# A change to a kernel

A Trainium2 kernel in Tile for eight cores. Each change is traced through the code before it is run; then its result is given, and at the end why.

## The inputs

From the reference program:

~~~python
D_MODEL = 1024
BATCH = 1
SEQ = 512
DEPTH = 2
CTX_LEN = 256
GRID_W = 64
N_EVEN = (DEPTH + 1) // 2
N_ODD = DEPTH // 2
EPS = 1e-6
RET_HEADS = 4
RET_HEAD_DIM = D_MODEL // 8
RET_W = RET_HEADS * RET_HEAD_DIM
RET_CHUNK = 128
ROPE_BASE = 10000.0
ROPE_PAIRS = (RET_HEAD_DIM // 8, 3 * RET_HEAD_DIM // 16, 3 * RET_HEAD_DIM // 16)
CONV_CH = D_MODEL // 2
CONV_K = 31
EVEN_IN = 4 * RET_W + 2 * CONV_CH
EVEN_MIX = RET_W + CONV_CH
POOL_CH = D_MODEL // 2
POOL_WINDOWS = (2, 4, 8, 16)
POOL_GROUPS = len(POOL_WINDOWS)
POOL_GC = POOL_CH // POOL_GROUPS
SG_CH = D_MODEL // 2
SG_GROUPS = 4
SG_GC = SG_CH // SG_GROUPS
SG_CHUNK = 128
ODD_IN = POOL_CH + 2 * SG_CH
ODD_MIX = POOL_CH + SG_CH
D_FF = ((8 * D_MODEL // 3 + 255) // 256) * 256
kernel_name = 'hybrid_retention_conformer_pool_gmlp_prefix_dit'
_first_inputs = setup_float32
_narrow_inputs = setup_float32
~~~

The reference program's inputs, by name, type and shape, before any split over the cores:

~~~text
x: bfloat16 [1, 512, 1024]
c: bfloat16 [1, 1024]
ctx: bfloat16 [1, 256, 1024]
c_ctx: bfloat16 [1024]
ada_w: bfloat16 [2, 1024, 6144]
ada_b: bfloat16 [2, 6144]
norm_w: bfloat16 [2, 2, 1024]
even_w_in: bfloat16 [1, 1024, 3072]
even_w_out: bfloat16 [1, 1024, 1024]
ret_decay_logit: bfloat16 [1, 2, 4]
conv_dw_w: bfloat16 [1, 31, 512]
conv_ln_w: bfloat16 [1, 512]
conv_ln_b: bfloat16 [1, 512]
odd_w_in: bfloat16 [1, 1024, 1536]
odd_w_out: bfloat16 [1, 1024, 1024]
pool_w: bfloat16 [1, 4, 128, 128]
pool_scale: bfloat16 [1, 512]
sg_ln_w: bfloat16 [1, 512]
sg_ln_b: bfloat16 [1, 512]
sg_w: bfloat16 [1, 4, 128, 128]
sg_b: bfloat16 [1, 4, 128]
ffn_w_gate: bfloat16 [2, 1024, 2816]
ffn_w_up: bfloat16 [2, 1024, 2816]
ffn_w_down: bfloat16 [2, 2816, 1024]
final_norm_w: bfloat16 [1024]
~~~

## The kernel

This version passes the check below. Parts that the changes do not touch are left out, as marked.

~~~python
import numpy as np
import ml_dtypes
import concourse.bass as bass
from concourse import mybir
BF = mybir.dt.bfloat16
F32 = mybir.dt.float32
AF = mybir.ActivationFunctionType
OP = mybir.AluOpType
G = [list(range(8))]
ALL = ("core_a", "core_b", "hbm")
EPS = 1e-6
POOL_WINDOWS = (2, 4, 8, 16)
def input_shard_spec():
    return {
        "ffn_w_gate": (None, None, ALL),
        "ffn_w_up": (None, None, ALL),
        "ffn_w_down": (None, ALL, None),
    }
def _rope_tables():
    l, lc = 512, 256
    pairs = (16, 24, 24)
    t = np.arange(l)
    xs = (np.full(l, float(lc)), (t // 64).astype(np.float64), (t % 64).astype(np.float64))
    cs = (np.arange(lc).astype(np.float64), np.zeros(lc), np.zeros(lc))
    def ang(ps):
        out = []
        for p, n in zip(ps, pairs):
            freq = 10000.0 ** (-np.arange(n) / n)
            out.append(p[:, None] * freq[None, :])
        return np.concatenate(out, axis=1)
# ... lines 31 to 35 left out
def _pool_tables():
    L = 512
    A = np.zeros((4, L, L))
# ... lines 39 to 48 left out
        g, sh = r // 2, r % 2
# ... lines 50 to 54 left out
def kernel(tc, ins, outs):
    nc = tc.nc
    V, A, GP, PE, SP = nc.vector, nc.scalar, nc.gpsimd, nc.tensor, nc.sync
# ... lines 58 to 72 left out
    ET = mybir.EngineType
# ... lines 74 to 79 left out
    ):
        cur = [P]
        def T(shape, dt, name):
            return cur[0].tile(shape, dt, name=name)
        def TP(shape, dt, name):
            return P.tile(shape, dt, name=name)
        pctr = [0]
        def PS(shape, dt=F32, b=None):
            if b is None:
                b = pctr[0] % 7
                pctr[0] += 1
            return PSP.tile(shape, dt, name="ps", tag=f"ps{b}")
        def bank(b=None):
            return PS([128, 512], b=b)
        def dep(i, on):
            tc.add_manual_dep(i.ins, on.ins.name, mybir.DependencyInfo(mybir.DependencyClass.Sync, mybir.DependencyReason.DATA), reason="dma order")
        bulk = []
        depth = [3]
        gate_on = [None]
        def bload(t, src):
            i = SP.dma_start(out=t, in_=src)
            if len(bulk) >= depth[0]:
                dep(i, bulk[-depth[0]])
            if gate_on[0] is not None:
                dep(i, gate_on[0])
                gate_on[0] = None
            bulk.append(i)
            return i
        def act(out, in_, func, **kw):
            return A.activation(out=out, in_=in_, func=func, **kw)
        def tt(out, a, b, op):
            return V.tensor_tensor(out=out, in0=a, in1=b, op=op)
        def ts(out, a, s1, op0, s2=None, op1=None):
            if op1 is None:
                return V.tensor_scalar(out=out, in0=a, scalar1=s1, scalar2=None, op0=op0)
            return V.tensor_scalar(out=out, in0=a, scalar1=s1, scalar2=s2, op0=op0, op1=op1)
        def stt(out, a, s1, b, op0, op1, **kw):
            return V.scalar_tensor_tensor(out=out, in0=a, scalar=s1, in1=b, op0=op0, op1=op1, **kw)
        LNEXP = "natural_log_exp_and_others"
# ... lines 119 to 140 left out
        ones = TP([128, 128], BF, "ones")
# ... lines 142 to 146 left out
        wbank = WPS.tile([128, 512], F32, name="wbank")
        def warm(n):
            for _ in range(n):
                PE.matmul(wbank[:], lhsT=ones[:], rhs=junk[:], start=True, stop=True)
        pid = nc.partition_id()
        hd = pid // 2
        sh = pid % 2
# ... lines 154 to 174 left out
        GP.dma_start(out=cw[0:16, 0, :], in_=cwe)
        GP.dma_start(out=cw[0:15, 1, :], in_=cwo)
        GP.dma_start(out=cw[1:16, 2, :], in_=cwo)
        GP.dma_start(out=cw[0:16, 3, :], in_=cwe)
        GP.dma_start(out=vecB[0:1, :], in_=ins["pool_scale"].rearrange("o (k p) -> (o k) p", p=128)[bass.ds(hd, 1), :])
        GP.dma_start(out=vecB[1:2, :], in_=ins["sg_ln_w"].rearrange("o (k p) -> (o k) p", p=128)[bass.ds(hd, 1), :])
        GP.dma_start(out=vecB[2:6, :], in_=adab[0][bass.ds(pid * 4 + 16, 4), :])
        GP.dma_start(out=vecB[6:12, :], in_=adab[1][bass.ds(pid * 6, 6), :])
        GP.dma_start(out=vecB[12:16, :], in_=ins["conv_ln_w"].rearrange("o (k p) -> (o k) p", p=128))
        GP.dma_start(out=vecB[16:20, :], in_=ins["conv_ln_b"].rearrange("o (k p) -> (o k) p", p=128))
        GP.dma_start(out=vecB[20:28, :], in_=ins["final_norm_w"].rearrange("(k p) -> k p", p=128))
# ... lines 186 to 194 left out
        ewo = T([128, 8, 1024], BF, "ewo")
        ada1 = TP([128, 8, 768], BF, "ada1")
# ... lines 197 to 202 left out
        def loads_tiny():
            SP.dma_start(out=sgbr[:], in_=ins["sg_b"][0][bass.ds(hd, 1), :])
            SP.dma_start(out=sglnb[:], in_=ins["sg_ln_b"][:, bass.ds(hd * 128, 128)])
            SP.dma_start(out=plw[:], in_=ins["pool_w"][0][bass.ds(hd, 1)].rearrange("o c d -> (o c) d"))
            bload(phalo[:], halo_d[bass.ds(pid, 1)].rearrange("o p t -> (o p) t"))
            bload(pown[:], own_d[bass.ds(pid, 1)].rearrange("o p b t -> (o p) b t"))
        def loads_1():
            bload(wab[:, :, 0:64], ewi[:, :, bass.ds(pid * 64 + 2048, 64)])
            bload(wab[:, :, 64:128], ewi[:, :, bass.ds(pid * 64 + 2560, 64)])
            bload(wk[:], ewi[:, :, bass.ds(hd * 128 + 512, 128)])
            bload(wq[:], ewi[:, :, bass.ds(hd * 128, 128)])
            bload(xt[:, 4:6, :], ins["ctx"][0].rearrange("(i p) d -> p i d", p=128))
            bload(wgg[:], ewi[:, :, bass.ds(hd * 128 + 1536, 128)])
            bload(wv[:], ewi[:, :, bass.ds(hd * 128 + 1024, 128)])
            bload(ktab[:], ktab_d[:])
            bload(xo[:], ins["x"][0][bass.ds(pid * 64, 64), :])
            depth[0] = 2
            for hf in range(2):
                bload(ada0b[:, 4 * hf:4 * hf + 4], adak[0][:, 4 * hf:4 * hf + 4, bass.ds(pid * 512 + 2048, 512)])
            ewok = ins["even_w_out"][0].rearrange("(k p) n -> p k n", p=128)
            for k in (4, 6, 0, 2):
                bload(ewo[:, k:k + 2, :], ewok[:, k:k + 2, :])
        def loads_1b(a, b):
            for k in range(a, b, 2):
                bload(ada1[:, k:k + 2], adak[1][:, k:k + 2, bass.ds(pid * 768, 768)])
        def load_sgw():
            SP.dma_start(out=sgw[:], in_=ins["sg_w"][0][bass.ds(hd, 1)].rearrange("o q p -> (o q) p"))
        def load_ffn(i):
            wg_ = P.tile([128, 8, 352], BF, name=f"fwg{i}", tag="fwg")
            wu_ = P.tile([128, 8, 352], BF, name=f"fwu{i}", tag="fwu")
            wd_ = P.tile([128, 3, 1024], BF, name=f"fwd{i}", tag="fwd")
            for hf in range(2):
                for w_, nm in ((wg_, "ffn_w_gate"), (wu_, "ffn_w_up")):
                    bload(w_[:, 4 * hf:4 * hf + 4], ins[nm][i].rearrange("(k p) n -> p k n", p=128)[:, 4 * hf:4 * hf + 4])
            return wg_, wu_, wd_
        def load_down(i, wd_):
            bload(wd_[:, 0:2, :], ins["ffn_w_down"][i][0:256, :].rearrange("(k p) n -> p k n", p=128))
            bload(wd_[0:96, 2, :], ins["ffn_w_down"][i][256:352, :])
        def sigm(t, w):
            act(t, t, AF.Exp, scale=-1.0)
            act(t, t, AF.Ln, bias=w)
            act(t, t, AF.Exp, scale=-1.0)
# ... lines 245 to 249 left out
        V.tensor_copy(out=cs[:], in_=cps[:])
        ts(ce[:], cs[:], -80.0, OP.max)
        act(ce[:], ce[:], AF.Exp, scale=-1.0)
        tt(i2[:], ident[:, 0:64], ident[:, 64:128], OP.add)
        ts(ce[:], ce[:], 1.0, OP.add)
        V.reciprocal(out=ce[:], in_=ce[:])
# ... lines 256 to 260 left out
        vA = TP([128, 34], F32, "vA")
# ... lines 262 to 265 left out
        def sq_act(i):
            act(sqj[:], xt[:, i, :], AF.Square, accum_out=ssq[:, i:i + 1])
        def sq_dve(i):
            stt(sqv[:], xt[:, i, :], 1.0, xt[:, i, :], OP.mult, OP.mult, accum_out=ssq[:, i:i + 1])
        def rst_of(i):
            act(rst[:, i:i + 2], ssq[:, i:i + 2], AF.Ln, scale=1.0 / 1024, bias=epst[:])
            act(rst[:, i:i + 2], rst[:, i:i + 2], AF.Exp, scale=-0.5)
        def xnorm(i):
            ts(xn[:, i, :], xt[:, i, :], rst[:, i:i + 1], OP.mult)
# ... lines 275 to 294 left out
        tt(lgo[:, 0:1], nlg[:, 0:1], basec[:], OP.mult)
        stt(lgo[:, 1:2], basec[:], 1.0, lg[:, 1:2], OP.add, OP.mult)
        stt(lgo[:, 3:4], basec[:], -511.0, nlg[:, 1:2], OP.add, OP.mult)
        act(c1[:], It[:, 256:896], AF.Exp, scale=lg[:, 0:1], bias=lgo[:, 2:3])
        V.tensor_copy(out=vA[:], in_=vAp[:])
        mps = PS([128, 2, 2], b=2)
        for j in range(2):
            for k in range(8):
                PE.matmul(mps[:, j, :], lhsT=ada0a[:, k, 128 * j:128 * j + 128], rhs=scT[:, k, :], start=(k == 0), stop=(k == 7))
        xnorm(0)
        xnorm(1)
        modAs = T([128, 2, 2], F32, "modAs")
        tt(modAs[:], mps[:], vA[:, 32:34].unsqueeze(2).to_broadcast([128, 2, 2]), OP.add)
        modA = T([128, 8, 2, 2], F32, "modA")
        loads_1()
        ffn0 = load_ffn(0)
        with tc.collective(replica_groups=G, shared_outs=[modA[:]], sems=1) as cc:
            inc = cc.remote_dma_broadcast_einops(modA[:], modAs[:], remote_sem=cc.sems[0], repeat="R p j v -> S p R j v")
            cc.wait_inc(cc.sems[0], inc, acquire=[modA[:]])
        tpb = [PS([128, 2, 512], BF, b=3 + j) for j in range(4)]
        def xT(k, i):
            PE.transpose(tpb[k // 2][:, k % 2, 128 * i:128 * i + 128], xn[:, i, 128 * k:128 * k + 128], ident)
# ... lines 317 to 322 left out
        act(c2[:], It[:, 256:896], AF.Exp, scale=nlg[:, 1:2], bias=lgo[:, 3:4])
        GP.tensor_tensor(out=Dc[:], in0=c1[:], in1=c2[:], op=OP.add)
        xnorm(2)
        xnorm(3)
# ... lines 327 to 359 left out
        def hqv(k):
            return hq[:, k, :, bass.ds(sh, 1), :].rearrange("p S o i -> p S (o i)")
        def v32(t):
            return t.rearrange("p (S i) -> p S i", i=32)
# ... lines 364 to 408 left out
        def qtv(a):
            return ktv[:, a, :, bass.ds(sh, 1), :].rearrange("p S o i -> p S (o i)")
# ... lines 411 to 422 left out
        with tc.collective(replica_groups=G, shared_outs=[crecv[:]], sems=1) as cc:
            inc = cc.remote_dma_broadcast_einops(crecv[:], csend[:].rearrange("p (S t) -> p S t", t=32), remote_sem=cc.sems[0], rearrange="R p S t -> S p R t")
            cc.wait_inc(cc.sems[0], inc, acquire=[crecv[:]])
        for k in range(8):
            if k % 2 == 0:
# ... lines 428 to 430 left out
        def dview(j):
            src, s0 = (Ds, 384 - 128 * j) if j < 4 else (Dc, 128 - 128 * (j - 4))
            return src[:, s0:s0 + 512].rearrange("p (s u) -> p s u", u=64)[:, :, 0:32]
        vsb = T([128, 6, 128], BF, "vsb")
        ssb = T([128, 6, 256], BF, "ssb")
        def vmm(hf):
            vp_ = PS([128, 3, 128], b=5 if hf == 0 else 0)
            for i in range(3):
                for k in range(8):
                    c0 = (3 * hf + i) * 128
                    PE.matmul(vp_[:, i, :], lhsT=hT[:, k, c0:c0 + 128], rhs=wv[:, k, :], start=(k == 0), stop=(k == 7))
            return vp_
        def score(jj, b):
            sp_ = PS([128, 2, 256], b=b)
            for u in range(2):
                j = 2 * jj + u
                PE.matmul(sp_[:, u, :], lhsT=kro[:, 128 * j:128 * j + 128], rhs=qro[:], start=True, stop=True)
            return sp_
        def smul(jj, sp_):
            for u in range(2):
                j = 2 * jj + u
                tt(v32(ssb[:, j, :]), v32(sp_[:, u, :]), dview(j), OP.mult)
# ... lines 453 to 468 left out
        act(cmu[:], cst[:], AF.Copy, scale=1.0 / 512)
        tt(kro[:, 512:768], kro[:, 512:768], krs[:, 512:768], OP.add)
        vp1 = vmm(1)
        FB = [(0, 128), (128, 128), (256, 96)]
        def ffn_bias(l, wts, Bv):
            wg_, wu_, wd_ = wts
            bb = T([128, 8], BF, f"bb{l}")
            bs = TP([128, 6], F32, f"bs{l}")
            def prep():
                V.tensor_copy(out=bb[:], in_=Bv)
            def run():
                bps = PS([128, 6], b=2)
                for f, (f0, fn) in enumerate(FB):
                    for u, w in enumerate((wg_, wu_)):
                        for k in range(8):
                            PE.matmul(bps[0:fn, 2 * f + u:2 * f + u + 1], lhsT=w[:, k, f0:f0 + fn], rhs=bb[:, k:k + 1], start=(k == 0), stop=(k == 7))
                def fin():
                    V.tensor_copy(out=bs[:, 0:4], in_=bps[:, 0:4])
                    V.tensor_copy(out=bs[0:96, 4:6], in_=bps[0:96, 4:6])
                return fin
            return bs, prep, run
        cce = T([128, 8, 32], F32, "cce")
        tt(cce[:], crecv[:], cmu[:].unsqueeze(1).to_broadcast([128, 8, 32]), OP.subtract)
        csq = T([128, 8, 32], BF, "csq")
        act(csq[:], cce[:], AF.Square)
# ... lines 494 to 504 left out
        vB = TP([128, 28], F32, "vB")
        def mods_mm(name, w, nb, p_, ks, open_=False):
            for k in ks:
                for j in range(nb):
                    PE.matmul(p_[:, j:j + 1], lhsT=w[:, k, 128 * j:128 * j + 128], rhs=scT[:, k, 0:1], start=(k == 0 and j == 0), stop=(k == 7 and j == nb - 1), skip_group_check=True)
        def mods_add(name, p_, nb, vrow):
            s_ = T([128, nb], F32, name + "s")
            tt(s_[:], p_[:], vB[:, vrow:vrow + nb], OP.add)
            return s_
        def mods_ag(name, s_, nb):
            d_ = TP([128, 8, nb], F32, name)
            with tc.collective(replica_groups=G, shared_outs=[d_[:]], sems=1) as cc:
                inc = cc.remote_dma_broadcast_einops(d_[:], s_[:], remote_sem=cc.sems[0], repeat="R p j -> S p R j")
                cc.wait_inc(cc.sems[0], inc, acquire=[d_[:]])
            return d_[:].rearrange("p r j -> p (r j)")
        smul(2, s2_)
# ... lines 521 to 532 left out
        mB = mods_ag("modB", sB, 4)
# ... lines 534 to 539 left out
        for c in (0, 1):
            ts(csc[:, c, :], cpk[:, c, :], vB[:, 12 + c:13 + c], OP.mult, vB[:, 16 + c:17 + c], OP.add)
        y2 = PS([128, 256], b=1)
        PE.matmul(y2[:], lhsT=ones[:], rhs=ysq[:], start=True, stop=True)
        yg = T([128, 256], F32, "yg")
        tt(yg[:], yps[:], gsl[:], OP.mult)
        ts(csg[:], csc[:], -40.0, OP.max)
        yr = T([128, 256], F32, "yr")
        act(yr[:], y2[:], AF.Ln, scale=1.0 / 128, bias=epst[:])
        act(csg[:], csg[:], AF.Exp, scale=-1.0)
        act(yr[:], yr[:], AF.Exp, scale=-0.5)
        rsend = T([128, 8, 32], BF, "rsend")
        ri = tt(rsend[:].rearrange("p S i -> p (S i)"), yg[:], yr[:], OP.mult)
        gate_on[0] = ri
        loads_1b(0, 6)
        def proj_first(w, rhs, ks, bks):
            ops_ = [PS([128, 4, 64], b=b) for b in bks]
            for n, k in enumerate(ks):
                for d in range(8):
                    PE.matmul(ops_[d // 4][:, d % 4, :], lhsT=w[:, k, 128 * d:128 * d + 128], rhs=rhs[:, k, :], start=(n == 0 and d % 4 == 0), stop=False, skip_group_check=True)
            return ops_
        mixT = T([128, 8, 64], BF, "mixT")
        rrecv = T([128, 8, 32], BF, "rrecv")
        with tc.collective(replica_groups=G, shared_outs=[rrecv[:]], sems=1) as cc:
            inc = cc.remote_dma_broadcast_einops(rrecv[:], rsend[:], remote_sem=cc.sems[0], rearrange="R p S t -> S p R t")
            cc.wait_inc(cc.sems[0], inc, acquire=[rrecv[:]])
        rrv = rrecv[:].rearrange("p (h s) i -> p h (s i)", s=2)
        act(csg[:], csg[:], AF.Ln, bias=onet[:])
        act(csg[:], csg[:], AF.Exp, scale=-1.0)
        tt(mixT[:, 4:8, :], csc[:], csg[:], OP.mult)
        xops = PS([128, 8, 64], BF, b=3)
        for k in range(8):
            PE.transpose(xops[:, k, :], xo[:, 128 * k:128 * k + 128], ident[0:64, 0:64])
        bs0, prep0, run0 = ffn_bias(0, ffn0, mB[:, 8:16])
        prep0()
        warm(2)
        x0 = TP([128, 8, 64], F32, "x0")
        act(x0[:], xops[:], AF.Copy)
        ops0 = proj_first(ewo, mixT, (4, 5, 6, 7), (0, 1))
        V.tensor_copy(out=mixT[:, 0:4, :], in_=rrv)
        def scale_vec(name, sc, nw):
            a = T([128, 8], F32, name)
            ts(a[:], sc, 1.0, OP.add)
            tt(a[:], a[:], nw, OP.mult)
            return a
        def bc(v, n, w=64):
            return v.unsqueeze(2).to_broadcast([128, n, w])
        def norm_begin(name, b):
            return PS([128, 65], b=b), P.tile([128, 8, 64], BF, name=name + "sq", tag="nsq")
        def norm_mm(st):
            for k in range(8):
                PE.matmul(st[0][:, 0:64], lhsT=ones[:], rhs=st[1][:, k, :], start=(k == 0), stop=(k == 7))
        def proj_second(name, ops_, w, rhs, ks, gate, xin, Av, b):
            x1 = TP([128, 8, 64], F32, name)
            xA = P.tile([128, 8, 64], BF, name=name + "A", tag="xA")
            st = norm_begin(name, b)
            for hh in range(2):
                for d in range(4 * hh, 4 * hh + 4):
                    for n, k in enumerate(ks):
                        PE.matmul(ops_[hh][:, d % 4, :], lhsT=w[:, k, 128 * d:128 * d + 128], rhs=rhs[:, k, :], start=False, stop=(n == 3 and d % 4 == 3), skip_group_check=True)
            for a, b in ((0, 2), (2, 8)):
                for d in range(a, b):
                    stt(x1[:, d, :], ops_[d // 4][:, d % 4, :], gate[:, d:d + 1], xin[:, d, :], OP.mult, OP.add)
                tt(xA[:, a:b, :], x1[:, a:b, :], bc(Av[:, a:b], b - a), OP.mult)
                act(st[1][:, a:b, :], x1[:, a:b, :], AF.Square)
            return x1, xA, st
        def ffn(l, hall, rall, bs, gate, wts, early, mid, inner, iouts, nsem):
            wg_, wu_, wd_ = wts
            rv = rall[:].rearrange("p r t -> p (r t)")
            if early is not None:
                early()
            warm(1)
            banks = [[bank(2 * f + u) for u in range(2)] for f in range(3)]
            for q, (ka, kb) in enumerate(((0, 2), (2, 4), (4, 8))):
                if q == 2 and mid is not None:
                    mid()
                for f, (f0, fn) in enumerate(FB):
                    for u, w in enumerate((wg_, wu_)):
                        for k in range(ka, kb):
                            PE.matmul(banks[f][u][0:fn, :], lhsT=w[:, k, f0:f0 + fn], rhs=hall[:, k].rearrange("p r t -> p (r t)"), start=(k == 0), stop=(k == 7))
            hid = cur[0].tile([128, 3, 512], BF, name=f"hid{l}", tag="hid")
            sl = cur[0].tile([128, 3, 512], BF, name=f"sl{l}", tag="sl")
            g1 = cur[0].tile([128, 3, 512], F32, name=f"g1{l}", tag="g1")
            u1 = cur[0].tile([128, 3, 512], F32, name=f"u1{l}", tag="u1")
            for f, (f0, fn) in enumerate(FB):
                tt(g1[0:fn, f, :], banks[f][0][0:fn, :], rv[0:fn], OP.mult)
                act(sl[0:fn, f, :], g1[0:fn, f, :], AF.Silu, bias=bs[0:fn, 2 * f:2 * f + 1])
                tt(u1[0:fn, f, :], banks[f][1][0:fn, :], rv[0:fn], OP.mult)
                stt(hid[0:fn, f, :], u1[0:fn, f, :], bs[0:fn, 2 * f + 1:2 * f + 2], sl[0:fn, f, :], OP.add, OP.mult)
            A.preload_act_table_set(LNEXP)
            rss = cur[0].tile([128, 8, 512], BF, name=f"rss{l}", tag="rss")
            PIECES = [(0, 2), (2, 4), (4, 6), (6, 7), (7, 8)]
            rsr = [cur[0].tile([128, 8, b - a, 64], BF, name=f"rsr{l}_{a}", tag=f"rsr{a}") for a, b in PIECES]
            dn = {}
            def d01(ds_):
                for d in ds_:
                    dn[d] = bank(d if d < 6 else d - 6)
                    for f in range(2):
                        PE.matmul(dn[d][:], lhsT=wd_[:, f, 128 * d:128 * d + 128], rhs=hid[:, f, :], start=(f == 0), stop=False)
            d01(range(0, 4))
            with tc.collective(replica_groups=G, shared_outs=[r[:] for r in rsr] + iouts, sems=5 + nsem) as cc:
                for pc, (a, b) in enumerate(PIECES):
                    if pc > 1:
                        d01(range(a, b))
                    for d in range(a, b):
                        PE.matmul(dn[d][:], lhsT=wd_[0:96, 2, 128 * d:128 * d + 128], rhs=hid[0:96, 2, :], start=False, stop=True)
                    if b - a == 2:
                        act(rss[:, a, :], dn[a][:], AF.Copy, scale=gate[:, a:a + 1])
                        li = ts(rss[:, a + 1, :], dn[a + 1][:], gate[:, a + 1:a + 2], OP.mult)
                    elif a % 2 == 0:
                        act(rss[:, a, :], dn[a][:], AF.Copy, scale=gate[:, a:a + 1])
                    else:
                        li = ts(rss[:, a, :], dn[a][:], gate[:, a:a + 1], OP.mult)
                    inc = cc.remote_dma_broadcast_einops(rsr[pc][:], rss[:, a:b].rearrange("p d (S t) -> p d S t", t=64), remote_sem=cc.sems[pc], rearrange="R p d S t -> S p R d t")
                    cc.wait_inc(cc.sems[pc], inc, acquire=[rsr[pc][:]])
                inner(cc, PIECES, rsr, li)
        A01 = scale_vec("A01", mB[:, 16:24], vA[:, 8:16])
        x1, xA, st = proj_second("x1", ops0, ewo, mixT, (0, 1, 2, 3), mB[:, 0:8], x0, A01, 6)
        hall0 = TP([128, 8, 8, 64], BF, "hall")
        rall0 = TP([128, 8, 64], F32, "rall")
        rs0 = TP([128, 64], F32, "rs")
        def entry(xA, st, hall, rall, rs):
            warm(2)
            norm_mm(st)
            act(rs[:], st[0][:, 0:64], AF.Ln, scale=1.0 / 1024, bias=epst[:])
            ri_ = act(rs[:], rs[:], AF.Exp, scale=-0.5)
            A.preload_act_table_set("silu_and_others")
            with tc.collective(replica_groups=G, shared_outs=[hall[:], rall[:]], sems=3) as cc:
                for q, (a, b) in enumerate(((0, 2), (2, 8))):
                    inc = cc.remote_dma_broadcast_einops(hall[:, a:b], xA[:, a:b, :], remote_sem=cc.sems[q], repeat="R p k t -> S p k R t")
                    cc.wait_inc(cc.sems[q], inc, acquire=[hall[:, a:b]])
                inc = cc.remote_dma_broadcast_einops(rall[:], rs[:], remote_sem=cc.sems[2], repeat="R p t -> S p R t")
                cc.wait_inc(cc.sems[2], inc, acquire=[rall[:]])
            return ri_
        ri_ = entry(xA, st, hall0, rall0, rs0)
        fin0 = run0()
        pC = PS([128, 6], b=6)
        fin0()
        epool.__exit__(None, None, None)
        lpool = tc.sbuf_pool(name="late", bufs=1, reuse_waits="tile")
        cur[0] = lpool.__enter__()
        owi = T([128, 8, 3, 128], BF, "owi")
        owo = T([128, 8, 1024], BF, "owo")
        owik = ins["odd_w_in"][0].rearrange("(k p) n -> p k n", p=128)
        owok = ins["odd_w_out"][0].rearrange("(k p) n -> p k n", p=128)
        def loads_2():
            for j, jj in enumerate((0, 2, 1)):
                bload(owi[:, :, j, :], owik[:, :, bass.ds(hd * 128 + 512 * jj, 128)])
        def loads_3():
            for k in (0, 2, 4, 6):
                bload(owo[:, k:k + 2, :], owok[:, k:k + 2, :])
        bbm = T([128, 8], BF, "bbm")
        bbw = T([128, 8, 128], BF, "bbw")
        A10 = T([128, 8], F32, "A10")
        A11 = T([128, 8], F32, "A11")
        x1A = T([128, 8, 64], F32, "x1A")
        mC = TP([128, 8, 6], F32, "modC")[:].rearrange("p r j -> p (r j)")
        wT = TP([128, 128], BF, "wT")
        mixs = TP([128, 2, 8, 64], BF, "mixs")
        GP.memset(mixs[:], 0.0)
        def mid0():
            mods_mm("modC", ada1, 6, pC, range(0, 8))
            sC = mods_add("modC", pC, 6, 6)
            mCt = mC.rearrange("p (r j) -> p r j", j=6)
            with tc.collective(replica_groups=G, shared_outs=[mCt], sems=1) as cc:
                inc = cc.remote_dma_broadcast_einops(mCt, sC[:], remote_sem=cc.sems[0], repeat="R p j -> S p R j")
                cc.wait_inc(cc.sems[0], inc, acquire=[mCt])
            GP.tensor_copy(out=bbm[:], in_=mC[:, 0:8])
            GP.tensor_copy(out=bbw[:], in_=mC[:, 0:8].unsqueeze(2).to_broadcast([128, 8, 128]))
            for a_, i_, v_ in ((A10, 8, 16), (A11, 32, 24)):
                GP.tensor_scalar(out=a_[:], in0=mC[:, i_:i_ + 8], scalar1=1.0, scalar2=None, op0=OP.add)
                GP.tensor_tensor(out=a_[:], in0=a_[:], in1=vA[:, v_:v_ + 8], op=OP.mult)
            GP.tensor_tensor(out=x1A[:], in0=x1[:], in1=bc(A10, 8), op=OP.mult)
        gate_on[0] = ri_
        depth[0] = 3
        loads_1b(6, 8)
        load_down(0, ffn0[2])
        load_sgw()
        loads_2()
        loads_tiny()
        loads_3()
        x2 = TP([128, 8, 64], F32, "x2")
        h1 = P.tile([128, 8, 64], BF, name="h1", tag="xA")
        nsq2 = T([128, 8, 2, 64], BF, "nsq2")
        rsx = T([128, 65], F32, "rsx")
        rsl = T([128, 65], F32, "rsl")
        rsall = T([128, 8, 65], F32, "rsall")
        bib = T([128, 257], F32, "bib")
        rws = T([1, 128], BF, "rws")
        tm = {}
        uw = T([128, 2, 128], F32, "uw")
        utt = T([128, 2, 128], F32, "utt")
        vst = T([128, 8, 2, 6], F32, "vst")
        rmix = T([128, 2, 8, 64], BF, "rmix")
        mix1 = T([128, 8, 64], BF, "mix1")
        rsT = T([128, 3], F32, "rsT")
        vt = T([128, 2, 128], F32, "vt")
# ... lines 737 to 741 left out
        uT = T([128, 2, 128], F32, "uT")
# ... lines 743 to 745 left out
        vc = T([128, 2, 128], BF, "vc")
        fout = {}
        def inner0(cc, PCS, rsr, li):
            st = PS([128, 65], b=6)
            pre = PS([128, 512], b=5)
            sem = 5
            wtp = PS([128, 128], BF, b=2)
            for pc, (a, b) in enumerate(PCS):
                sb_ = PS([128, b - a, 64], b=(3, 4, 0, 1, 3)[pc])
                for r in range(8):
                    PE.matmul(sb_[:], lhsT=ident, rhs=rsr[pc][:, r], start=(r == 0), stop=(r == 7))
                if pc == 2:
                    for k in range(4):
                        PE.matmul(pre[:, 0:256], lhsT=bbw[:, k, :], rhs=owi[:, k, 0:2, :], start=(k == 0), stop=False)
                if pc == 4:
                    for k in range(4, 8):
                        PE.matmul(pre[:, 0:256], lhsT=bbw[:, k, :], rhs=owi[:, k, 0:2, :], start=False, stop=(k == 7))
                    for k in range(8):
                        PE.matmul(pre[:, 256:257], lhsT=owi[:, k, 2, :], rhs=bbm[:, k:k + 1], start=(k == 0), stop=(k == 7))
                    PE.matmul(pre[0:1, 384:512], lhsT=ones[:, 0:1], rhs=wT[:], start=True, stop=True)
                if pc == 0:
                    PE.transpose(wtp[:], sgw[:], ident)
                for d in range(a, b):
                    stt(h1[:, d, :], sb_[:, d - a, :], A10[:, d:d + 1], x1A[:, d, :], OP.mult, OP.add)
                inc = cc.remote_dma_broadcast_einops(hall0[:, a:b], h1[:, a:b, :], remote_sem=cc.sems[sem], repeat="R p k t -> S p k R t")
                cc.wait_inc(cc.sems[sem], inc, acquire=[hall0[:, a:b]])
                sem += 1
                tt(x2[:, a:b, :], sb_[:], x1[:, a:b, :], OP.add)
                act(nsq2[:, a:b], x2[:, a:b, :].unsqueeze(2).to_broadcast([128, b - a, 2, 64]), AF.Square)
                if pc == 0:
                    act(wT[:], wtp[:], AF.Copy)
            tm["t"] = PS([128, 256], b=0), PS([128, 256], b=1)
            tm["u"] = PS([128, 256], b=4)
            tm["h"] = PS([128, 128], b=3)
            tok = hall0[:].rearrange("p k r t -> p k (r t)")
            def inp(pc):
                a, b = PCS[pc]
                for k in range(a, b):
                    f, l_ = (k == 0), (k == 7)
                    for blk in range(2):
                        PE.matmul(tm["t"][blk][:], lhsT=tok[:, k, bass.ds(sh * 256 + 128 * blk, 128)], rhs=owi[:, k, 0:2, :], start=f, stop=l_)
                    PE.matmul(tm["u"][:], lhsT=owi[:, k, 2, :], rhs=tok[:, k, bass.ds(sh * 256, 256)], start=f, stop=l_)
                    PE.matmul(tm["h"][:], lhsT=tok[:, k, bass.ds(256 - sh * 128, 128)], rhs=owi[:, k, 0, :], start=f, stop=l_)
# ... lines 789 to 798 left out
            inc = cc.remote_dma_broadcast_einops(rsall[:], rsx[:], remote_sem=cc.sems[sem], repeat="R p f -> S p R f")
            cc.wait_inc(cc.sems[sem], inc, acquire=[rsall[:]])
            sem += 1
            for pc in range(5):
# ... lines 803 to 807 left out
            def rst_copy(c, n, b0):
                for e in range(2):
                    V.tensor_copy(out=rsT[64 * e:64 * e + 64, c:c + n], in_=rsv[64 * e:64 * e + 64, bass.ds(b0, n), e])
            rst_copy(0, 2, sh * 2)
            for b in range(2):
                stt(vt[:, b, :], tm["t"][b][:, 128:256], rsT[:, b:b + 1], bib[:, 128:256], OP.mult, OP.add)
            for b in range(2):
                act(vg[:, b, :], vt[:, b, :], AF.Gelu)
            tt(us[:].rearrange("p (r t) -> p r t", t=64), tm["u"][:].rearrange("p (r t) -> p r t", t=64), rsall[:, bass.ds(sh * 4, 4), 0:64], OP.mult)
            act(uT[:].rearrange("p b t -> p (b t)"), us[:], AF.Gelu, bias=bib[:, 256:257])
            for b in range(2):
                bi_ = V.bn_stats(out=bst[:, b, :], in_=vg[:, b, :])
            inc = cc.remote_dma_broadcast_einops(vst[:], bst[:], remote_sem=cc.sems[sem], repeat="R p b c -> S p R b c")
            cc.wait_inc(cc.sems[sem], inc, acquire=[vst[:]])
            sem += 1
            gate_on[0] = bi_
            fout["f"] = load_ffn(1)
            for b in range(2):
                stt(pcs[:, b, :], tm["t"][b][:, 0:128], rsT[:, b:b + 1], bib[:, 0:128], OP.mult, OP.add)
            rst_copy(2, 1, 2 - sh)
            stt(pch[:], tm["h"][:], rsT[:, 2:3], bib[:, 0:128], OP.mult, OP.add)
            warm(4)
            mp = PS([128, 256], b=5)
            PE.matmul(mp[:], lhsT=pcs[:, 0, :], rhs=pown[:, 0, :], start=True, stop=False)
            PE.matmul(mp[:], lhsT=pcs[:, 1, :], rhs=pown[:, 1, :], start=False, stop=False)
            PE.matmul(mp[:], lhsT=pch[:], rhs=phalo[:], start=False, stop=True)
            A.preload_act_table_set(LNEXP)
            tt(utt[:], uT[:], tps[:].unsqueeze(1).to_broadcast([128, 2, 128]), OP.mult)
            ts(uw[:], uT[:], vB[:, 1:2], OP.mult)
            vsv = vst[:].rearrange("p (g s) b c -> p s g b c", s=2)
            for b in range(2):
                V.bn_aggr(out=bag[:, b, :], in_=vsv[:, bass.ds(sh, 1), :, b, :].rearrange("p o g c -> p (o g) c"))
            act(vrs[:], bag[:, :, 1], AF.Ln, bias=epst[:])
            act(vrs[:], vrs[:], AF.Exp, scale=-0.5)
            V.tensor_copy(out=ms[:], in_=mp[:])
            pp2 = PS([128, 256], b=3)
            PE.matmul(pp2[:], lhsT=plw[:], rhs=ms[:], start=True, stop=True)
            for b in range(2):
                ts(vc[:, b, :], vg[:, b, :], bag[:, b, 0:1], OP.subtract, vrs[:, b:b + 1], OP.mult)
            act(mixs[:, 0, bass.ds(sh * 4, 4), :], pp2[:].rearrange("p (r t) -> p r t", t=64), AF.Copy, scale=vB[:, 0:1])
            inc = cc.remote_dma_broadcast_einops(rmix[:, 0], mixs[:, 0], remote_sem=cc.sems[sem], rearrange="R p S t -> S p R t")
            cc.wait_inc(cc.sems[sem], inc, acquire=[rmix[:, 0]])
            sem += 1
            warm(4)
            gp_ = PS([128, 2, 128], b=4)
            for b in range(2):
                PE.matmul(gp_[:, b, :], lhsT=vc[:, b, :], rhs=wT[:], start=True, stop=True)
            tt(uw[:], gp_[:], uw[:], OP.mult)
            tt(mixs[:, 1, bass.ds(sh * 4, 4), :], uw[:].rearrange("p b (e t) -> p (b e) t", t=64), utt[:].rearrange("p b (e t) -> p (b e) t", t=64), OP.add)
            inc = cc.remote_dma_broadcast_einops(rmix[:, 1], mixs[:, 1], remote_sem=cc.sems[sem], rearrange="R p S t -> S p R t")
            cc.wait_inc(cc.sems[sem], inc, acquire=[rmix[:, 1]])
            rmv = rmix[:].rearrange("p j (g s) t -> p j g s t", s=2)
            V.tensor_copy(out=mix1[:, 0:4, :], in_=rmv[:, 0, :, bass.ds(ph, 1), :].rearrange("p g o t -> p g (o t)"))
            warm(4)
            fout["o"] = proj_first(owo, mix1, (0, 1, 2, 3), (0, 1))
            V.tensor_copy(out=mix1[:, 4:8, :], in_=rmv[:, 1, :, bass.ds(ph, 1), :].rearrange("p g o t -> p g (o t)"))
        ffn(0, hall0, rall0, bs0, mB[:, 24:32], ffn0, None, mid0, inner0, [hall0[:], rsall[:], vst[:], rmix[:]], 9)
        ffn1 = fout["f"]
        ops1 = fout["o"]
        bs1, prep1, run1 = ffn_bias(1, ffn1, mC[:, 24:32])
        prep1()
        x3, xA, st = proj_second("x3", ops1, owo, mix1, (4, 5, 6, 7), mC[:, 16:24], x2, A11, 6)
        fwv = T([128, 8], F32, "fwv")
        def early1():
            V.tensor_copy(out=fwv[:], in_=vB[:, 20:28])
        gate_on[0] = entry(xA, st, hall0, rall0, rs0)
        load_down(1, ffn1[2])
        run1()()
        x4 = T([128, 8, 64], F32, "x4")
        yw = T([128, 8, 64], BF, "yw")
        sq4 = T([128, 8, 64], BF, "sq4")
        ys = T([64, 2, 512], BF, "ys")
        yall = T([64, 2, 8, 512], BF, "yall")
        def inner1(cc, PCS, rsr, li):
            rst4 = PS([64, 1], b=6)
            ytp = [PS([64, 512], BF, b=b) for b in (4, 5)]
            def ysum(pc):
                a, b = PCS[pc]
                sb_ = PS([128, b - a, 64], b=(2, 3)[pc % 2])
                for r in range(8):
                    PE.matmul(sb_[:], lhsT=ident, rhs=rsr[pc][:, r], start=(r == 0), stop=(r == 7))
                tt(x4[:, a:b, :], sb_[:], x3[:, a:b, :], OP.add)
                act(sq4[:, a:b, :], x4[:, a:b, :], AF.Square)
                tt(yw[:, a:b, :], x4[:, a:b, :], bc(fwv[:, a:b], b - a), OP.mult)
            def ytr(pc):
                a, b = PCS[pc]
                for d in range(a, b):
                    PE.matmul(rst4[:], lhsT=sq4[:, d, :], rhs=ones[:, 0:1], start=(d == 0), stop=(d == 7))
                for d in range(a, b):
                    PE.transpose(ytp[d // 4][:, 128 * (d % 4):128 * (d % 4) + 128], yw[:, d, :], ident)
# ... lines 898 to 909 left out
            act(fr[:], fr[:], AF.Exp, scale=-0.5)
            act(ys[:, 0, :], ytp[0][:], AF.Copy, scale=fr[:])
            ts(ys[:, 1, :], ytp[1][:], fr[:], OP.mult)
            for q in range(2):
                inc = cc.remote_dma_broadcast_einops(yall[:, q], ys[:, q, :], remote_sem=cc.sems[5 + q], repeat="R p f -> S p R f")
                cc.wait_inc(cc.sems[5 + q], inc, acquire=[yall[:, q]])
        ffn(1, hall0, rall0, bs1, mC[:, 40:48], ffn1, early1, None, inner1, [yall[:]], 2)
        for q in range(2):
            SP.dma_start(out=out[0].rearrange("(r p) d -> p r d", p=64)[:, :, 512 * q:512 * q + 512], in_=yall[:, q])
        lpool.__exit__(None, None, None)
~~~

## The check

Each version is built for the chip and then run in the instruction-level simulator with its race detector on. The run must end, and the outputs must be finite and agree with the reference within bounds. A version can fail by a data race, a semaphore race, a deadlock, NaN or inf, wrong values, a read of memory that it has not written, or a refusal by the build. The simulator fills memory that was never written with NaN and refuses most reads of bytes that still belong to an earlier tile. Tile gives a tile its slot at its first write; tiles of one tag take their slots in the order in which the code first writes them, while other ready work may be reordered; a deadlock over slots is found when the kernel is built. The race detector takes semaphore waits and drains, with what follows from them, as order. Queue order serves between TensorE's matmuls and transposes, except in the row-tile case below; on another engine it does not order a compute instruction's write after an earlier compute instruction's read, whatever the distance. It also counts as data races, when nothing orders them, two engines on one PSUM bank and 32-partition quadrant, reads included; two matmuls from different row tiles of one tiling mode into one bank and quadrant; and two Pool instructions in which different Q7 cores both read or both write the same 16 partitions, the cores being counted from each operand's start partition. A wait on an engine's compute instruction covers its earlier compute instructions. Most reads of SBUF or PSUM bytes last written under another tensor's name are refused, padding included.

## Change 1, to the kernel above

~~~diff
--- before.py
+++ after.py
@@ -227,14 +227,14 @@
                 bload(ada1[:, k:k + 2], adak[1][:, k:k + 2, bass.ds(pid * 768, 768)])
         def load_sgw():
             SP.dma_start(out=sgw[:], in_=ins["sg_w"][0][bass.ds(hd, 1)].rearrange("o q p -> (o q) p"))
-        def load_ffn(i):
+        def alloc_ffn(i):
             wg_ = P.tile([128, 8, 352], BF, name=f"fwg{i}", tag="fwg")
             wu_ = P.tile([128, 8, 352], BF, name=f"fwu{i}", tag="fwu")
             wd_ = P.tile([128, 3, 1024], BF, name=f"fwd{i}", tag="fwd")
-            for hf in range(2):
-                for w_, nm in ((wg_, "ffn_w_gate"), (wu_, "ffn_w_up")):
-                    bload(w_[:, 4 * hf:4 * hf + 4], ins[nm][i].rearrange("(k p) n -> p k n", p=128)[:, 4 * hf:4 * hf + 4])
             return wg_, wu_, wd_
+        def load_ffn(i, wts, hf):
+            for w_, nm in zip(wts, ("ffn_w_gate", "ffn_w_up")):
+                bload(w_[:, 4 * hf:4 * hf + 4], ins[nm][i].rearrange("(k p) n -> p k n", p=128)[:, 4 * hf:4 * hf + 4])
         def load_down(i, wd_):
             bload(wd_[:, 0:2, :], ins["ffn_w_down"][i][0:256, :].rearrange("(k p) n -> p k n", p=128))
             bload(wd_[0:96, 2, :], ins["ffn_w_down"][i][256:352, :])
@@ -307,7 +307,7 @@
         tt(modAs[:], mps[:], vA[:, 32:34].unsqueeze(2).to_broadcast([128, 2, 2]), OP.add)
         modA = T([128, 8, 2, 2], F32, "modA")
         loads_1()
-        ffn0 = load_ffn(0)
+        loads_1b(0, 8)
         with tc.collective(replica_groups=G, shared_outs=[modA[:]], sems=1) as cc:
             inc = cc.remote_dma_broadcast_einops(modA[:], modAs[:], remote_sem=cc.sems[0], repeat="R p j v -> S p R j v")
             cc.wait_inc(cc.sems[0], inc, acquire=[modA[:]])
@@ -477,7 +477,7 @@
             def prep():
                 V.tensor_copy(out=bb[:], in_=Bv)
             def run():
-                bps = PS([128, 6], b=2)
+                bps = PS([128, 6], b=6)
                 for f, (f0, fn) in enumerate(FB):
                     for u, w in enumerate((wg_, wu_)):
                         for k in range(8):
@@ -551,7 +551,8 @@
         rsend = T([128, 8, 32], BF, "rsend")
         ri = tt(rsend[:].rearrange("p S i -> p (S i)"), yg[:], yr[:], OP.mult)
         gate_on[0] = ri
-        loads_1b(0, 6)
+        ffn0 = alloc_ffn(0)
+        load_ffn(0, ffn0, 0)
         def proj_first(w, rhs, ks, bks):
             ops_ = [PS([128, 4, 64], b=b) for b in bks]
             for n, k in enumerate(ks):
@@ -572,6 +573,8 @@
             PE.transpose(xops[:, k, :], xo[:, 128 * k:128 * k + 128], ident[0:64, 0:64])
         bs0, prep0, run0 = ffn_bias(0, ffn0, mB[:, 8:16])
         prep0()
+        pC = PS([128, 6], b=5)
+        mods_mm("modC", ada1, 6, pC, range(0, 6))
         warm(2)
         x0 = TP([128, 8, 64], F32, "x0")
         act(x0[:], xops[:], AF.Copy)
@@ -600,9 +603,9 @@
             for a, b in ((0, 2), (2, 8)):
                 for d in range(a, b):
                     stt(x1[:, d, :], ops_[d // 4][:, d % 4, :], gate[:, d:d + 1], xin[:, d, :], OP.mult, OP.add)
-                tt(xA[:, a:b, :], x1[:, a:b, :], bc(Av[:, a:b], b - a), OP.mult)
+                xi = tt(xA[:, a:b, :], x1[:, a:b, :], bc(Av[:, a:b], b - a), OP.mult)
                 act(st[1][:, a:b, :], x1[:, a:b, :], AF.Square)
-            return x1, xA, st
+            return x1, xA, st, xi
         def ffn(l, hall, rall, bs, gate, wts, early, mid, inner, iouts, nsem):
             wg_, wu_, wd_ = wts
             rv = rall[:].rearrange("p r t -> p (r t)")
@@ -612,11 +615,12 @@
             banks = [[bank(2 * f + u) for u in range(2)] for f in range(3)]
             for q, (ka, kb) in enumerate(((0, 2), (2, 4), (4, 8))):
                 if q == 2 and mid is not None:
-                    mid()
+                    fin = mid()
                 for f, (f0, fn) in enumerate(FB):
                     for u, w in enumerate((wg_, wu_)):
                         for k in range(ka, kb):
                             PE.matmul(banks[f][u][0:fn, :], lhsT=w[:, k, f0:f0 + fn], rhs=hall[:, k].rearrange("p r t -> p (r t)"), start=(k == 0), stop=(k == 7))
+            fin()
             hid = cur[0].tile([128, 3, 512], BF, name=f"hid{l}", tag="hid")
             sl = cur[0].tile([128, 3, 512], BF, name=f"sl{l}", tag="sl")
             g1 = cur[0].tile([128, 3, 512], F32, name=f"g1{l}", tag="g1")
@@ -654,7 +658,7 @@
                     cc.wait_inc(cc.sems[pc], inc, acquire=[rsr[pc][:]])
                 inner(cc, PIECES, rsr, li)
         A01 = scale_vec("A01", mB[:, 16:24], vA[:, 8:16])
-        x1, xA, st = proj_second("x1", ops0, ewo, mixT, (0, 1, 2, 3), mB[:, 0:8], x0, A01, 6)
+        x1, xA, st, xi = proj_second("x1", ops0, ewo, mixT, (0, 1, 2, 3), mB[:, 0:8], x0, A01, 6)
         hall0 = TP([128, 8, 8, 64], BF, "hall")
         rall0 = TP([128, 8, 64], F32, "rall")
         rs0 = TP([128, 64], F32, "rs")
@@ -672,9 +676,9 @@
                 cc.wait_inc(cc.sems[2], inc, acquire=[rall[:]])
             return ri_
         ri_ = entry(xA, st, hall0, rall0, rs0)
-        fin0 = run0()
-        pC = PS([128, 6], b=6)
-        fin0()
+        mods_mm("modC", ada1, 6, pC, range(6, 8))
+        sC = mods_add("modC", pC, 6, 6)
+        mC = mods_ag("modC", sC, 6)
         epool.__exit__(None, None, None)
         lpool = tc.sbuf_pool(name="late", bufs=1, reuse_waits="tile")
         cur[0] = lpool.__enter__()
@@ -689,35 +693,30 @@
             for k in (0, 2, 4, 6):
                 bload(owo[:, k:k + 2, :], owok[:, k:k + 2, :])
         bbm = T([128, 8], BF, "bbm")
-        bbw = T([128, 8, 128], BF, "bbw")
+        bp = T([128, 384], F32, "bp")
+        bp16 = T([128, 384], BF, "bp16")
         A10 = T([128, 8], F32, "A10")
         A11 = T([128, 8], F32, "A11")
         x1A = T([128, 8, 64], F32, "x1A")
-        mC = TP([128, 8, 6], F32, "modC")[:].rearrange("p r j -> p (r j)")
         wT = TP([128, 128], BF, "wT")
         mixs = TP([128, 2, 8, 64], BF, "mixs")
         GP.memset(mixs[:], 0.0)
-        def mid0():
-            mods_mm("modC", ada1, 6, pC, range(0, 8))
-            sC = mods_add("modC", pC, 6, 6)
-            mCt = mC.rearrange("p (r j) -> p r j", j=6)
-            with tc.collective(replica_groups=G, shared_outs=[mCt], sems=1) as cc:
-                inc = cc.remote_dma_broadcast_einops(mCt, sC[:], remote_sem=cc.sems[0], repeat="R p j -> S p R j")
-                cc.wait_inc(cc.sems[0], inc, acquire=[mCt])
-            GP.tensor_copy(out=bbm[:], in_=mC[:, 0:8])
-            GP.tensor_copy(out=bbw[:], in_=mC[:, 0:8].unsqueeze(2).to_broadcast([128, 8, 128]))
-            for a_, i_, v_ in ((A10, 8, 16), (A11, 32, 24)):
-                GP.tensor_scalar(out=a_[:], in0=mC[:, i_:i_ + 8], scalar1=1.0, scalar2=None, op0=OP.add)
-                GP.tensor_tensor(out=a_[:], in0=a_[:], in1=vA[:, v_:v_ + 8], op=OP.mult)
-            GP.tensor_tensor(out=x1A[:], in0=x1[:], in1=bc(A10, 8), op=OP.mult)
-        gate_on[0] = ri_
+        for a_, i_, v_ in ((A10, 8, 16), (A11, 32, 24)):
+            GP.tensor_scalar(out=a_[:], in0=mC[:, i_:i_ + 8], scalar1=1.0, scalar2=None, op0=OP.add)
+            GP.tensor_tensor(out=a_[:], in0=a_[:], in1=vA[:, v_:v_ + 8], op=OP.mult)
+        GP.tensor_tensor(out=x1A[:], in0=x1[:], in1=bc(A10, 8), op=OP.mult)
+        gate_on[0] = xi
+        load_ffn(0, ffn0, 1)
         depth[0] = 3
-        loads_1b(6, 8)
         load_down(0, ffn0[2])
         load_sgw()
         loads_2()
         loads_tiny()
         loads_3()
+        wk_ = [owi[:, k].rearrange("p j f -> p (j f)") for k in range(8)]
+        GP.tensor_scalar(out=bp[:], in0=wk_[0], scalar1=mC[:, 0:1], scalar2=None, op0=OP.mult)
+        for k in range(1, 8):
+            GP.scalar_tensor_tensor(out=bp[:] if k < 7 else bp16[:], in0=wk_[k], scalar=mC[:, k:k + 1], in1=bp[:], op0=OP.mult, op1=OP.add)
         x2 = TP([128, 8, 64], F32, "x2")
         h1 = P.tile([128, 8, 64], BF, name="h1", tag="xA")
         nsq2 = T([128, 8, 2, 64], BF, "nsq2")
@@ -755,13 +754,8 @@
                 for r in range(8):
                     PE.matmul(sb_[:], lhsT=ident, rhs=rsr[pc][:, r], start=(r == 0), stop=(r == 7))
                 if pc == 2:
-                    for k in range(4):
-                        PE.matmul(pre[:, 0:256], lhsT=bbw[:, k, :], rhs=owi[:, k, 0:2, :], start=(k == 0), stop=False)
-                if pc == 4:
-                    for k in range(4, 8):
-                        PE.matmul(pre[:, 0:256], lhsT=bbw[:, k, :], rhs=owi[:, k, 0:2, :], start=False, stop=(k == 7))
-                    for k in range(8):
-                        PE.matmul(pre[:, 256:257], lhsT=owi[:, k, 2, :], rhs=bbm[:, k:k + 1], start=(k == 0), stop=(k == 7))
+                    PE.matmul(pre[:, 0:256], lhsT=ones[:], rhs=bp16[:, 0:256], start=True, stop=True)
+                    PE.matmul(pre[:, 256:257], lhsT=bp16[:, 256:384], rhs=ones[:, 0:1], start=True, stop=True)
                     PE.matmul(pre[0:1, 384:512], lhsT=ones[:, 0:1], rhs=wT[:], start=True, stop=True)
                 if pc == 0:
                     PE.transpose(wtp[:], sgw[:], ident)
@@ -821,7 +815,8 @@
             cc.wait_inc(cc.sems[sem], inc, acquire=[vst[:]])
             sem += 1
             gate_on[0] = bi_
-            fout["f"] = load_ffn(1)
+            fout["f"] = alloc_ffn(1)
+            load_ffn(1, fout["f"], 0)
             for b in range(2):
                 stt(pcs[:, b, :], tm["t"][b][:, 0:128], rsT[:, b:b + 1], bib[:, 0:128], OP.mult, OP.add)
             rst_copy(2, 1, 2 - sh)
@@ -832,47 +827,47 @@
             PE.matmul(mp[:], lhsT=pcs[:, 1, :], rhs=pown[:, 1, :], start=False, stop=False)
             PE.matmul(mp[:], lhsT=pch[:], rhs=phalo[:], start=False, stop=True)
             A.preload_act_table_set(LNEXP)
-            tt(utt[:], uT[:], tps[:].unsqueeze(1).to_broadcast([128, 2, 128]), OP.mult)
-            ts(uw[:], uT[:], vB[:, 1:2], OP.mult)
             vsv = vst[:].rearrange("p (g s) b c -> p s g b c", s=2)
             for b in range(2):
                 V.bn_aggr(out=bag[:, b, :], in_=vsv[:, bass.ds(sh, 1), :, b, :].rearrange("p o g c -> p (o g) c"))
             act(vrs[:], bag[:, :, 1], AF.Ln, bias=epst[:])
             act(vrs[:], vrs[:], AF.Exp, scale=-0.5)
             V.tensor_copy(out=ms[:], in_=mp[:])
+            tt(utt[:], uT[:], tps[:].unsqueeze(1).to_broadcast([128, 2, 128]), OP.mult)
             pp2 = PS([128, 256], b=3)
             PE.matmul(pp2[:], lhsT=plw[:], rhs=ms[:], start=True, stop=True)
             for b in range(2):
                 ts(vc[:, b, :], vg[:, b, :], bag[:, b, 0:1], OP.subtract, vrs[:, b:b + 1], OP.mult)
+            ts(uw[:], uT[:], vB[:, 1:2], OP.mult)
             act(mixs[:, 0, bass.ds(sh * 4, 4), :], pp2[:].rearrange("p (r t) -> p r t", t=64), AF.Copy, scale=vB[:, 0:1])
             inc = cc.remote_dma_broadcast_einops(rmix[:, 0], mixs[:, 0], remote_sem=cc.sems[sem], rearrange="R p S t -> S p R t")
             cc.wait_inc(cc.sems[sem], inc, acquire=[rmix[:, 0]])
             sem += 1
-            warm(4)
+            warm(2)
             gp_ = PS([128, 2, 128], b=4)
             for b in range(2):
                 PE.matmul(gp_[:, b, :], lhsT=vc[:, b, :], rhs=wT[:], start=True, stop=True)
             tt(uw[:], gp_[:], uw[:], OP.mult)
-            tt(mixs[:, 1, bass.ds(sh * 4, 4), :], uw[:].rearrange("p b (e t) -> p (b e) t", t=64), utt[:].rearrange("p b (e t) -> p (b e) t", t=64), OP.add)
+            gate_on[0] = tt(mixs[:, 1, bass.ds(sh * 4, 4), :], uw[:].rearrange("p b (e t) -> p (b e) t", t=64), utt[:].rearrange("p b (e t) -> p (b e) t", t=64), OP.add)
             inc = cc.remote_dma_broadcast_einops(rmix[:, 1], mixs[:, 1], remote_sem=cc.sems[sem], rearrange="R p S t -> S p R t")
             cc.wait_inc(cc.sems[sem], inc, acquire=[rmix[:, 1]])
+            load_ffn(1, fout["f"], 1)
             rmv = rmix[:].rearrange("p j (g s) t -> p j g s t", s=2)
             V.tensor_copy(out=mix1[:, 0:4, :], in_=rmv[:, 0, :, bass.ds(ph, 1), :].rearrange("p g o t -> p g (o t)"))
             warm(4)
             fout["o"] = proj_first(owo, mix1, (0, 1, 2, 3), (0, 1))
             V.tensor_copy(out=mix1[:, 4:8, :], in_=rmv[:, 1, :, bass.ds(ph, 1), :].rearrange("p g o t -> p g (o t)"))
-        ffn(0, hall0, rall0, bs0, mB[:, 24:32], ffn0, None, mid0, inner0, [hall0[:], rsall[:], vst[:], rmix[:]], 9)
+        ffn(0, hall0, rall0, bs0, mB[:, 24:32], ffn0, None, run0, inner0, [hall0[:], rsall[:], vst[:], rmix[:]], 9)
         ffn1 = fout["f"]
         ops1 = fout["o"]
         bs1, prep1, run1 = ffn_bias(1, ffn1, mC[:, 24:32])
         prep1()
-        x3, xA, st = proj_second("x3", ops1, owo, mix1, (4, 5, 6, 7), mC[:, 16:24], x2, A11, 6)
+        x3, xA, st, xi = proj_second("x3", ops1, owo, mix1, (4, 5, 6, 7), mC[:, 16:24], x2, A11, 6)
         fwv = T([128, 8], F32, "fwv")
         def early1():
             V.tensor_copy(out=fwv[:], in_=vB[:, 20:28])
         gate_on[0] = entry(xA, st, hall0, rall0, rs0)
         load_down(1, ffn1[2])
-        run1()()
         x4 = T([128, 8, 64], F32, "x4")
         yw = T([128, 8, 64], BF, "yw")
         sq4 = T([128, 8, 64], BF, "sq4")
@@ -913,7 +908,7 @@
             for q in range(2):
                 inc = cc.remote_dma_broadcast_einops(yall[:, q], ys[:, q, :], remote_sem=cc.sems[5 + q], repeat="R p f -> S p R f")
                 cc.wait_inc(cc.sems[5 + q], inc, acquire=[yall[:, q]])
-        ffn(1, hall0, rall0, bs1, mC[:, 40:48], ffn1, early1, None, inner1, [yall[:]], 2)
+        ffn(1, hall0, rall0, bs1, mC[:, 40:48], ffn1, early1, run1, inner1, [yall[:]], 2)
         for q in range(2):
             SP.dma_start(out=out[0].rearrange("(r p) d -> p r d", p=64)[:, :, 512 * q:512 * q + 512], in_=yall[:, q])
         lpool.__exit__(None, None, None)
~~~

### Trace

1. The hunks, in order.
 - `load_ffn` splits into `alloc_ffn` (tags fwg, fwu, fwd in P) and a per-half loader.
 - `loads_1b(0, 8)` replaces the first `load_ffn(0)`, so ada1 (a P tile) is filled early.
 - `bps` moves from tag ps2 to ps6.
 - `alloc_ffn(0)` and half 0 of the load now follow `ri`.
 - `pC` moves to ps5, with k 0..5 summed before the projection.
 - `proj_second` also returns `xi`.
 - `ffn` calls `fin = mid()` at q == 2, and `fin()` after the matmuls.
 - k 6..7 of modC, `mods_add` and `mods_ag` come before `epool.__exit__`.
 - bbw is dropped; bp (F32, 384) and bp16 (BF, 384) are added. The A10, A11 and x1A work leaves `mid0`.
 - Half 1 of ffn0 is gated on xi. Pool builds bp in eight operations.
 - `pre` uses three matmuls at pc 2.
 - ffn1 loads in halves; utt and uw move; one `warm` shrinks.
 - `run0` and `run1` become the `mid` argument, and `run1()()` is removed.

2. Weight loads. Does each half land in the right place? For hf = 0, k 0..3 of wg and wu are written; for hf = 1, k 4..7. `zip(wts, (...))` stops after two names, so wd is left to `load_down`. Matmuls at q = 0 and 1 need k 0..3 and q = 2 needs k 4..7. `run` needs all eight and sits at q = 2, traced after both halves. For ffn1, half 0 follows the bn_stats gate and half 1 follows the mixs add; both are traced before `ffn(1, ...)`. This is covered by the tile dependencies.

3. Gates on SP. Can a gated load hold up its own gate? Half 0 of ffn0 waits on `ri`, the product forming rsend, whose inputs come from earlier loads. Half 1 waits on `xi`, whose inputs are ops0, ewo, mixT, x0, mB and vA; ewo is loaded inside `loads_1`, ahead of it. In ffn1, half 1 waits on the mixs add, which reads uw, formed from gp_, and utt, and not fwg. No printed gate depends on a load behind it.

4. pC in bank 5. The first matmul has `start=(k == 0 and j == 0)`, so it clears the bank's bits once. Columns 1..5 then overwrite at k = 0 and add at k = 1..5. The remaining k = 6 and 7 add with no start, and `stop` comes at k = 7, j = 5. Between the parts, the printed code writes banks 0 and 1 (ops0), 3 (xops), 6 (norm) and wbank. The PSUM page of the Trainium skill makes a zero region the bank and the quadrants written, so none of those clears bank 5. The next ps5 tile is `bank(5)` in ffn, first written after `mods_add` reads pC in trace order.

5. bps in bank 6. Does it meet the norm tile? `st` is PS b=6 and its last read is the Ln into rs in `entry`. bps is first written at q == 2, later. The FFN banks are 0..5, and inner0's `st` and inner1's `rst4` take ps6 after `fin()`. Inside bps, six columns are completed one after another; a later start clears bits but not finished data. The copy of rows 0:96 for columns 4:6 matches fn = 96. Both ffn calls pass a `mid`, so `fin` is always bound, and bs is written before the Silu bias reads it.

6. modC. `mods_ag` creates the TP tile modC of [128, 8, 6] and returns 48 columns, the old shape. sC is a T tile in the pool of that moment, and the collective reading it is traced before the exit. Uses at 0:8, 8:16, 16:24, 24:32, 32:40 and 40:48 stay in range.

7. The bias sum. `owi[:, k]` is [128, 3, 128], flattened to 384. Trip k = 0 writes bp; trips 1..6 add into bp; trip 7 writes bp16. Ones transposed times bp16[:, 0:256] sums partitions into every row, what bbw gave over eight k. bp16[:, 256:384] transposed times a ones column gives the u bias, j = 2, in pre[:, 256]. The partial sums are F32 and only the last result is rounded. owi is loaded in trace before the Pool operations. Every operand is in SBUF at partition 0, so each Q7 core keeps its own partitions. The Trainium skill does not say whether `scalar_tensor_tensor` is available on GpSimd; no refusal follows from the lines. The three starts in bank 5 touch disjoint columns of completed sums. wT is written by ScalarE at pc 0 and read at pc 2, so it still comes first.

8. bbm is still created, but is no longer written or read. It therefore gets no first write. Late space changes by 1536 + 768 - 2048 bytes, a small figure.

9. uw and utt. `ts(uw)` now follows vc but still precedes `tt(uw[:], gp_[:], uw[:], ...)`; utt precedes its add into mixs. Each reads uT, written earlier. The shorter `warm` touches only wbank.

10. What did the removed `run0()` before `epool.__exit__` carry? In `ffn_bias`, `bb = T([128, 8], BF, f"bb{l}")`, while `bs` is TP. T allocates from `cur[0]`. `cur[0]` is changed in printed lines only by `cur[0] = lpool.__enter__()`, after `ffn_bias(0, ...)`. The assignment of the early pool is in left-out lines. However, ewo is a T tile beside the TP tile ada1, and `epool.__exit__` with a swap of `cur[0]` makes epool the current pool there. So bb0 belongs to epool.

11. `prep0()` writes bb0 before the exit. Previously `fin0 = run0()` traced the matmuls with `rhs=bb[:, k:k + 1]` before `epool.__exit__(None, None, None)`. Now `ffn(0, ..., run0, ...)` traces them at q == 2, after the exit and after lpool has been opened. In between, writes to owi, owo, bp, bp16, A10, A11 and x1A go into late tiles, which may take the bytes epool gave up. bs0, ffn0 and mB are in P, so bb0 is the one closed-pool operand of this read.

12. Might something still order it? bb1 is created under lpool and read before lpool closes, so run1 is sound. For bb0, a release built from all accessors, including later-traced ones, would make a late tile wait for run0's matmuls. These depend on hall0, fwg, fwu and bb0 and not on a late tile, so no cycle would arise and values would be right. If the release is fixed at the exit, a late write may land first and the matmul reads bytes under another tile's name. Whether a late tile covers bb0's few bytes cannot be summed, as the early layout is partly left out.

13. Weighing. Arithmetic, banks, gates and loads close. The one suspicion left is the read of bb0 after its pool is closed, newly made by moving `run0`. It would most likely surface as a read of bytes belonging to a later tile; a race on the same bytes or a builder refusal is less likely. A pass remains possible if the release tracks the late reads or no late tile reaches those bytes.

Verdict before the run: it reads memory that it has not written, or goes out of bounds (chance of passing: 33 in 100).

### Result

The version was refused by the build.

~~~text
ValueError: I-890: Engine Pool is invalid for TensorScalarPtr instruction. Must be DVE. A scalar_tensor_tensor runs only on the Vector engine (DVE), and the compiler refuses the program. Use nc.vector.scalar_tensor_tensor
~~~

## Trying a fix

The message names engine Pool on a TensorScalarPtr instruction and says that a scalar_tensor_tensor runs only on the Vector engine. The change adds the only Pool calls of it: `GP.scalar_tensor_tensor` over `range(1, 8)`, seven calls that add `wk_[k]` times `mC[:, k:k + 1]` to `bp`. Step 7 met this line and let it pass. The call before the loop, `GP.tensor_scalar`, also takes a pointer scalar on Pool, which the passing version does nowhere, so a repair should move all eight to Vector through `ts` and `stt`. Splitting on Pool would need a scratch tile. Steps 10 to 12 name a second suspicion: `bb0` is read by `run0` after its likely pool has closed. It belongs in P; one shared tag serves `bb0` and `bb1`, and unused `bbm` can go.

~~~diff
--- before.py
+++ after.py
@@ -473,5 +473,5 @@
         def ffn_bias(l, wts, Bv):
             wg_, wu_, wd_ = wts
-            bb = T([128, 8], BF, f"bb{l}")
+            bb = P.tile([128, 8], BF, name=f"bb{l}", tag="bb")
             bs = TP([128, 6], F32, f"bs{l}")
             def prep():
@@ -693,5 +693,4 @@
             for k in (0, 2, 4, 6):
                 bload(owo[:, k:k + 2, :], owok[:, k:k + 2, :])
-        bbm = T([128, 8], BF, "bbm")
         bp = T([128, 384], F32, "bp")
         bp16 = T([128, 384], BF, "bp16")
@@ -715,7 +714,7 @@
         loads_3()
         wk_ = [owi[:, k].rearrange("p j f -> p (j f)") for k in range(8)]
-        GP.tensor_scalar(out=bp[:], in0=wk_[0], scalar1=mC[:, 0:1], scalar2=None, op0=OP.mult)
+        ts(bp[:], wk_[0], mC[:, 0:1], OP.mult)
         for k in range(1, 8):
-            GP.scalar_tensor_tensor(out=bp[:] if k < 7 else bp16[:], in0=wk_[k], scalar=mC[:, k:k + 1], in1=bp[:], op0=OP.mult, op1=OP.add)
+            stt(bp[:] if k < 7 else bp16[:], wk_[k], mC[:, k:k + 1], bp[:], OP.mult, OP.add)
         x2 = TP([128, 8, 64], F32, "x2")
         h1 = P.tile([128, 8, 64], BF, name="h1", tag="xA")
~~~

All eight steps of the bias sum then run on Vector, with the same operands and rounding, and no Pool scalar_tensor_tensor is left. Vector waits for the owi loads, whose gate xi is earlier, so no cycle should arise. `bb0` outlives the early pool; `bb1` is first written after `run0` has read `bb0`. P gains 16 bytes per partition before padding, while both other pools lose at least as much. The risks are the 256 bytes that the change adds to the late pool and some fault in left-out lines. Chance of passing: 77 in 100.

The patched version passed the check.

The run confirms, in the check and not on a chip, that the sum builds and agrees with the reference on Vector. This cures the refusal; the sum no longer runs on Pool. Not proven alone: moving the first call, and moving `bb0`, whose pool is in left-out lines. "which the passing version does nowhere" holds for printed lines only. "256 bytes" should be 232 before padding: `sC` (24) leaves too. In the patched version it is 200, since `bb1` (16) moves to P and `bbm` (16) leaves too.

## Why change 1 failed

The rule comes from the message: this operation belongs to DVE alone, whatever its operand values, shapes and dtypes. The message does not say which call of the loop was refused. Before the change the lines were protected because the helper `stt` sends the operation to `V`, and the printed Pool compute used `tensor_tensor`, `tensor_scalar`, `tensor_copy` and `memset`; the bias sums themselves ran as matmuls over `bbw` and `bbm`.

On a chip. The build refuses this version, so no program exists and nothing reaches a chip.

The trace in hindsight. Step 7 reached the deciding line and passed over it. It left open whether GpSimd takes `scalar_tensor_tensor` and concluded that "no refusal follows from the lines", yet the last step counted the arithmetic as closed. The printed code gave a warning: every other Pool call shown was of another kind. A new pairing of operation and engine deserved to be the main risk.

Steps 10 to 13 rested the forecast on `bb0`, read by `run0` after `epool.__exit__`. The build refused the version before any such read could show, and the patched version moves `bb0` to P, so no printed run tests that order alone. The printed runs neither bear out nor refute the suspicion. Step 12 had named a release covering later-traced readers as a way for it to hold.

Step 8's byte figures are right: 1536 for `bp`, 768 for `bp16`, 2048 for `bbw`. Its sum for the late space is not complete: it leaves out `sC`, a T tile that moves from the late pool to the early one. Step 4 lists bank 3 among the writes between the two parts of `pC`, but the code writes the `xops` transposes before the first part; its conclusion about bank 5 does not depend on this.

To carry over. When a change issues an operation on Pool that the printed kernel so far issues only on the Vector engine, settle first whether Pool accepts it: the message here shows that `scalar_tensor_tensor` is refused there, while the patched version, with the same operation on Vector, passed.
